# A change to a kernel

A Trainium2 kernel in raw Bass. Each change is traced through the code before it is run; then its result is given, and at the end why.

## The inputs

From the reference program:

~~~python
D_MODEL = 1024
BATCH = 1
SEQ = 512
DEPTH = 1
DEC_BATCH = 1
DEC_SEQ = 32
PAST_LEN = 512
CHUNK = 64
GDN_HEADS = 8
GDN_DK = 128
GDN_DV = 128
GDN_DIM = GDN_HEADS * GDN_DK
GDN_VDIM = GDN_HEADS * GDN_DV
QKV_DIM = 2 * GDN_DIM + GDN_VDIM
CONV_W = 4
LRU_WIDTH = D_MODEL
LRU_BLOCKS = 8
LRU_BW = LRU_WIDTH // LRU_BLOCKS
LRU_C = 8.0
V_END = QKV_DIM
Z_END = V_END + GDN_VDIM
B_END = Z_END + GDN_HEADS
A_END = B_END + GDN_HEADS
LX_END = A_END + LRU_WIDTH
IN_DIM = LX_END + LRU_WIDTH
MIX_DIM = GDN_VDIM + LRU_WIDTH
N_EXPERTS = 64
TOP_K = 8
N_GROUPS = 8
TOPK_GROUPS = 4
EXPERT_FF = 256
SHARED_FF = 256
ROUTED_SCALE = 2.5
MOE_BLOCK = 128
DN_ALPHA = (2.0 * DEPTH) ** 0.25
DN_BETA = (8.0 * DEPTH) ** -0.25
LN_EPS = 1e-5
RMS_EPS = 1e-6
kernel_name = 'hybrid_gdn_rglru_moe_stream_step'
~~~

The reference program's inputs, by name, type and shape:

~~~text
x_prompt: float32 [1, 512, 1024]
x_sample: float32 [1, 32, 1024]
state_gdn_conv: float32 [1, 1, 3, 3072]
state_gdn: float32 [1, 1, 8, 128, 128]
state_lru_conv: float32 [1, 1, 3, 1024]
state_lru: float32 [1, 1, 1024]
w_in: float32 [1, 1024, 6160]
gdn_conv_w: float32 [1, 4, 3072]
gdn_a_log: float32 [1, 8]
gdn_dt_bias: float32 [1, 8]
gdn_norm_w: float32 [1, 128]
lru_conv_w: float32 [1, 4, 1024]
lru_conv_b: float32 [1, 1024]
lru_wa: float32 [1, 8, 128, 128]
lru_ba: float32 [1, 1024]
lru_wx: float32 [1, 8, 128, 128]
lru_bx: float32 [1, 1024]
lru_lambda: float32 [1, 1024]
w_out: float32 [1, 2048, 1024]
ln1_g: float32 [1, 1024]
ln1_b: float32 [1, 1024]
router_w: float32 [1, 1024, 64]
router_bias: float32 [1, 64]
exp_w_gate: float32 [1, 64, 1024, 256]
exp_w_up: float32 [1, 64, 1024, 256]
exp_w_down: float32 [1, 64, 256, 1024]
sh_w_gate: float32 [1, 1024, 256]
sh_w_up: float32 [1, 1024, 256]
sh_w_down: float32 [1, 256, 1024]
ln2_g: float32 [1, 1024]
ln2_b: float32 [1, 1024]
~~~

## The kernel

This version passes the check below. Parts that the changes do not touch are left out, as marked.

~~~python
import functools
from contextlib import ExitStack
import numpy as np
import concourse.bass as bass
from concourse import mybir
F32 = mybir.dt.float32
BF16 = mybir.dt.bfloat16
I32 = mybir.dt.int32
U32 = mybir.dt.uint32
F32R = mybir.dt.float32r
ALU = mybir.AluOpType
ACT = mybir.ActivationFunctionType
AX = mybir.AxisListType
P = 128
D = 1024
SEQ = 512
DEC = 32
H = 8
DC = D // P
TILES = SEQ // P
# ... lines 21 to 27 left out
TW = S0 + DEC + 1
# ... lines 29 to 35 left out
FF = 256
FC = FF // P
# ... lines 38 to 47 left out
LEVELS = 7
# ... lines 49 to 59 left out
for _name, _n in (("conv_w", 4 * 32), ("conv_b", 32), ("hist", 3 * 32), ("h0", DC), ("lam", DC), ("gate_b", 2 * DC),
                  ("dt", H), ("a_log", H), ("norm_w", 1), ("route_b", NE)):
# ... lines 62 to 73 left out
    def link(self, instruction):
        self.done(instruction).wait()
class Views:
    def __init__(self, tile, table):
        self.tile, self.table = tile, table
    def __call__(self, name, *dims):
        at, n = self.table[name]
        view = self.tile[:, at:at + n]
        if dims:
            names = [f"d{i}" for i in range(len(dims))]
            view = view.rearrange(f"p ({' '.join(names)}) -> p {' '.join(names)}", **dict(zip(names, dims)))
# ... lines 85 to 99 left out
class Memory:
    def __init__(self, nc, ctx):
        self.nc, self.ctx = nc, ctx
        self.consts = Views(self.sbuf(ctx, "consts", N_CONSTS), CONSTS)
        self.params = Views(self.sbuf(ctx, "params", N_PARAMS), PARAMS)
        self.routing = self.sbuf(ctx, "routing", ROUTING)
# ... lines 106 to 111 stand in the diff
        return ctx.enter_context(self.nc.sbuf_tensor(name, [P, words], dt))
    def mixed_rows(self, ctx):
# ... lines 114 to 119 stand in the diff
        self.delta_consts = Views(self.sbuf(ctx, "delta_consts", N_DELTA_CONSTS), DELTA_CONSTS)
    def shared_weights(self, ctx):
        self.wide = self.sbuf(ctx, "wide", 2 * DC * D)
        self.last_down = self.sbuf(ctx, "last_down", FC * D)
        self.w_gu = [self.carve(self.wide, i * W_GU, W_GU) for i in range(RAW)]
        self.w_dn = [self.carve(tile, at, FC, D) for tile, at in
                     ((self.wide, RAW * W_GU), (self.wide, RAW * W_GU + FC * D), (self.last_down, 0))]
        self.rows = [self.carve(self.zt, D * i, D) for i in range(ROWS)]
        self.rows_gathered = [ctx.enter_context(self.nc.semaphore(f"rows_gathered_{i}")) for i in range(ROWS)]
        self.gu_loaded, self.dn_loaded = ([ctx.enter_context(self.nc.semaphore(f"expert_{n}_loaded_{i}"))
                                           for i in range(RAW)] for n in ("gate_up", "down"))
    def carve(self, tile, at, *dims):
        n = int(np.prod(dims))
        view = tile[:, at:at + n]
        if len(dims) > 1:
            names = [f"d{i}" for i in range(len(dims))]
            view = view.rearrange(f"p ({' '.join(names)}) -> p {' '.join(names)}", **dict(zip(names, dims)))
        return view
def projection_stage(nc, mem, dram):
    with ExitStack() as ctx:
        def sem(name):
            return ctx.enter_context(nc.semaphore(name))
        C, PR = mem.consts, mem.params
# ... lines 143 to 149 stand in the diff
        t_r = take("rate", DC, TW)
        raw = [take(f"raw{i}", RW) for i in range(4)]
        conv = [take(f"conv{i}", TW) for i in range(2)]
        qkv = carve(mem.qkv, 0, NQ, TW)
        t_i, xc = qkv[:, 8:16, :], qkv[:, 16:24, :]
        zt = carve(mem.zt, 0, DC, TW)
        x_t, mult = zt, zt
# ... lines 157 to 162 left out
        small = ctx.enter_context(nc.sbuf_tensor("small", [P, 640], F32))
# ... lines 164 to 171 left out
        tails = ctx.enter_context(nc.sbuf_tensor("tails", [P, 32, 2 * GAP], F32))
        s_const, s_wba, s_gates = sem("consts_loaded"), sem("w_ba_loaded"), sem("gates_loaded")
        s_x = [sem("x_left_loaded"), sem("x_right_loaded")]
# ... lines 175 to 195 left out
        def _(sp):
# ... lines 197 to 204 left out
            for half in range(2):
                ks = slice(4 * half, 4 * half + 4)
                sp.dma_start(x_t[:, ks, :], dram["x_t"][:, ks, :]).then_inc(s_x[half], 16)
# ... lines 208 to 248 left out
        def project_ba(pe):
            pe.wait_ge(s_wba, 16)
            for k in range(DC):
                if k % 4 == 0:
                    pe.wait_ge(s_x[k // 4], 16)
# ... lines 254 to 300 left out
        def _(act):
            def split(m):
                if m < NCH:
                    act.wait_ge(s_win[m % 2], (m // 2 + 1) * 16)
                    nc.scalar.activation(w_hi[m % 2], w_raw[m % 2], ACT.Copy).then_inc(s_whi, 1)
# ... lines 306 to 311 left out
            def gate(b):
# ... lines 313 to 323 left out
            def square(b):
                act.wait_ge(s_a, b + 1)
                act.wait_ge(s_gated, b + 1)
                nc.scalar.activation(xc[:, b, :], t_r[:, b, :], ACT.Square).then_inc(s_sq, 1)
# ... lines 328 to 337 left out
            for k in range(DC):
                act.wait_ge(s_x[k // 4], 16)
# ... lines 340 to 385 left out
            for j in range(8):
                act.wait_ge(s_proj, 40 + j + 1)
                two_halves(j, halves(zt[:, j, :]), ACT.Silu).then_inc(s_psum, 1)
                split(42 + j)
        @block.vector
        def _(dve):
            steps = Steps(dve, s_v)
            def split(m):
                if m < NCH:
                    dve.wait_ge(s_whi, m + 1)
                    nc.vector.tensor_tensor(w_lo[m % 2], w_raw[m % 2], w_hi[m % 2], ALU.subtract).then_inc(s_wlo, 1)
# ... lines 397 to 425 left out
            def scan(b):
# ... lines 427 to 431 left out
                nc.vector.tensor_tensor_scan(out=mult[:, b, S0:TW], data0=t_r[:, b, S0:TW], data1=t_i[:, b, S0:TW],
                                             initial=PR("h0")[:, b:b + 1], op0=ALU.mult, op1=ALU.add).then_inc(s_lru, 1)
# ... lines 434 to 471 left out
            nc.vector.tensor_scalar(gate_half, PR("gate_b"), 0.5, None, ALU.mult).then_inc(s_softp, 1)
            valid = C("valid").unsqueeze(2).to_broadcast([P, TILES + 1, H])
# ... lines 474 to 503 left out
def token_tiles():
    return [(t, t * P, P, LEVELS, 0) for t in range(TILES)] + [(TILES, S0, DEC, 5, 1)]
def delta_rule_stage(nc, mem, dram, spent):
    with ExitStack() as ctx:
        def sem(name):
# ... lines 509 to 526 stand in the diff
        norm, row_f, ks_f, kd_f, qs_f = (
            [carve(small, 80 + 48 * buffer + at, n) for buffer in range(3)]
            for at, n in ((0, 2 * H), (16, H), (24, H), (32, H), (40, H)))
        few_work = mem.sbuf(ctx, "sample_work", 7 * H * DEC)
        lower_few, attn_few, x_inv_few, x_inv_t_few, joined_few, *row_mask_few = (
            carve(few_work, H * DEC * i, H, DEC) for i in range(7))
        state_rows = ((rhs, new, o_state, o, o_sq), (x_inv, joined, lower_t, decay, row_mask[0]))
        ident_b = ctx.enter_context(nc.sbuf_tensor("ident_bf16", [P, P], BF16))
        future_b = ctx.enter_context(nc.sbuf_tensor("future_bf16", [P, 4 * P], BF16))
        s_state, s_setup, s_egd = sem("state_loaded"), sem("masks_ready"), sem("decay_to_end_ready")
        s_sq, s_ss, s_ssr, s_root = sem("squares_ready"), sem("square_sums_ready"), sem("square_sums_read"), sem("roots_ready")
        s_mask = sem("masks_scaled")
        s_osq, s_rms, s_oroot, s_ors = sem("o_squared"), sem("o_square_sums_ready"), sem("o_root_ready"), sem("o_factor_ready")
        s_vt, s_kt = sem("v_transposed"), sem("k_transposed")
        s_vb, s_kd = sem("v_beta_ready"), sem("k_decayed_ready")
        s_norm, s_rg, s_grow, s_et = sem("factors_ready"), sem("decay_rows_ready"), sem("decay_sums_ready"), sem("decay_ready")
        s_kk, s_kq, s_u, s_at = sem("kk_ready"), sem("kq_ready"), sem("lower_ready"), sem("attention_ready")
        s_pa, s_p, s_px, s_x = sem("join_product"), sem("join_ready"), sem("join_applied"), sem("inverse_ready")
        s_ks, s_r, s_vn, s_vns = sem("k_state_ready"), sem("rhs_ready"), sem("new_values"), sem("new_values_read")
        s_os, s_osr, s_oa, s_o = sem("q_state_ready"), sem("q_state_read"), sem("attended"), sem("o_ready")
        s_su, s_s = sem("state_update"), sem("state_ready")
# ... lines 548 to 553 left out
        block = ctx.enter_context(nc.Block())
        groups = [(g, slice(4 * g, 4 * g + 4)) for g in range(2)]
        def in_bank(b, rows, width):
            return mem.bank[b][0:rows, :].rearrange("p (h i) -> p h i", h=4)[:, :, 0:width]
        def inverse_steps(t, level, g):
            return 2 * LEVELS * t + 2 * level + g + 1
        def mask_steps(t, level):
            return LEVELS * t + level + 1
        def turn(t):
            return (0, 2, 3, 4, 1)[t]
        def factor_set(t):
# ... lines 565 to 570 stand in the diff
            return x_inv_t[t % 2] if t < TILES else x_inv_t_few
        def attention(t):
            return attn_t[t % 2] if t < TILES else attn_few
        def few(b, part):
            return mem.bank[b][0:DEC, H * DEC * part:H * DEC * (part + 1)].rearrange("p (h i) -> p h i", h=H)
        eye_few = mem.consts("ident")[0:DEC, 0:DEC].unsqueeze(1).to_broadcast([DEC, H, DEC])
        levels_few = token_tiles()[TILES][3]
# ... lines 578 to 583 stand in the diff
            sp.dma_start(dram["states"][1], state[1]).then_inc(s_out, 16)
            sp.wait_ge(s_out, 32)
        tiles = token_tiles()
        @block.tensor
        def _(pe):
            def sums(t):
# ... lines 590 to 595 left out
                elif t >= 2:
                    pe.wait_ge(s_s, 2 * (t - 1))
                for j in range(2 * H):
                    last = nc.tensor.matmul(mem.bank[6][0:w, j:j + 1], squares[:, j, 0:w], C("ones")[:, 0:1],
                                            start=True, stop=True)
                last.then_inc(s_ss, 1)
            def columns(t):
                _, at, w, _, _ = tiles[t]
                return [qkv[:, 8 * i:8 * i + 8, at:at + w] for i in range(3)]
# ... lines 605 to 611 stand in the diff
                                                   columns(t)[which][:, 4 * g + h, :], C("ident"))
                    last.then_inc(done, 1)
            def decay_rows(t):
                w = tiles[t][2]
                pe.wait_ge(s_rg, turn(t) + 1)
                for g, hs in groups:
                    nc.tensor.matmul(in_bank(4 + g, w, w), C("ones")[0:w, 0:w], rg[0:w, hs, 0:w], start=True, stop=False)
                    nc.tensor.matmul(in_bank(4 + g, w, w), ident_b[0:w, 0:w],
                                     future_b[0:w, :].rearrange("p (h i) -> p h i", h=4)[:, :, 0:w],
                                     start=False, stop=True).then_inc(s_grow, 1)
            def with_k(t, which, first_bank, read, done):
                w = tiles[t][2]
                k, other = columns(t)[1], columns(t)[which]
                for g, hs in groups:
                    pe.wait_ge(read, 2 * t + g + 1)
                    for h in range(4):
                        last = nc.tensor.matmul(in_bank(first_bank + g, w, w)[:, h, :], k[:, 4 * g + h, :],
                                                other[:, 4 * g + h, :], start=True, stop=True)
                    last.then_inc(done, 1)
            def join_product(t, level):
                _, _, w, levels, _ = tiles[t]
                xt = x_inv_t[t % 2]
                for g, hs in groups:
                    if level:
                        pe.wait_ge(s_x, inverse_steps(t, level - 1, g))
# ... lines 637 to 639 left out
                    for h in range(4):
                        out, left = in_bank(4 + g, w, w)[:, h, :], lower_t[0:w, 4 * g + h, 0:w]
                        if level:
                            last = nc.tensor.matmul(out, left, x_inv[0:w, 4 * g + h, 0:w], start=True, stop=True)
                        else:
                            last = nc.tensor.transpose(out, left, C("ident")[0:w, 0:w])
                    last.then_inc(s_pa, 1)
            def join_applied(t, level):
                _, _, w, levels, _ = tiles[t]
                xt = x_inv_t[t % 2]
                for g, hs in groups:
                    pe.wait_ge(s_p, inverse_steps(t, level, g))
# ... lines 652 to 661 left out
                            last = nc.tensor.transpose(out, left, C("ident")[0:w, 0:w])
# ... lines 663 to 714 left out
            def on_state(t, which, done, read=None):
# ... lines 716 to 719 left out
                elif t:
                    pe.wait_ge(s_s, 2 * t)
                for g, hs in groups:
                    if read:
                        pe.wait_ge(read, 2 * t + g + 1)
                    for h in range(4):
                        last = nc.tensor.matmul(in_bank(state_bank(t) + g, w, P)[:, h, :], left[:, 4 * g + h, :],
                                                state[stream][:, 4 * g + h, :], start=True, stop=True)
                    last.then_inc(done, 1)
            def k_state(t):
# ... lines 730 to 734 left out
                else:
                    pe.wait_ge(s_p, inverse_steps(TILES - 1, LEVELS - 1, 1))
                on_state(t, 1, s_ks)
            def new_values(t):
                w = tiles[t][2]
                for g, hs in groups:
                    pe.wait_ge(s_r, 2 * t + g + 1)
                    for h in range(4):
                        last = nc.tensor.matmul(in_bank(state_bank(t) + g, w, P)[:, h, :],
                                                inverse_t(t)[0:w, 4 * g + h, 0:w], of_state(t)[0][0:w, 4 * g + h, :], start=True, stop=True)
# ... lines 745 to 747 left out
            def attend(t):
                w = tiles[t][2]
                for g, hs in groups:
                    pe.wait_ge(s_osr, 2 * t + g + 1)
                    for h in range(4):
                        last = nc.tensor.matmul(in_bank(state_bank(t) + g, w, P)[:, h, :],
                                                attention(t)[0:w, 4 * g + h, 0:w], of_state(t)[1][0:w, 4 * g + h, :], start=True, stop=True)
                    last.then_inc(s_oa, 1)
            def update(t):
                w = tiles[t][2]
                for g, hs in groups:
                    pe.wait_ge(s_o, 2 * t + g + 1)
                    for h in range(4):
                        last = nc.tensor.matmul(in_bank(state_bank(t) + g, P, P)[:, h, :],
                                                k_dec[t % 2][0:w, 4 * g + h, :], of_state(t)[1][0:w, 4 * g + h, :], start=True, stop=True)
                    last.then_inc(s_su, 1)
            def transpose_o(t):
                w = tiles[t][2]
# ... lines 766 to 776 stand in the diff
            for t in range(TILES):
                transposed(t, 2, 0, s_vt)
                if t:
# ... lines 780 to 786 left out
                with_k(t, 1, 0, s_vb, s_kk)
                if t:
                    q_state(t - 1)
                with_k(t, 0, 2, s_kd, s_kq)
                if t:
                    attend(t - 1)
                for level in range(LEVELS):
# ... lines 794 to 801 left out
                    if t and level == 1:
                        update(t - 1)
# ... lines 804 to 806 left out
                    if t and level == LEVELS - 1:
# ... lines 808 to 812 left out
            for part in (new_values, q_state, attend, update, transpose_o):
                part(TILES - 1)
                part(TILES)
        @block.scalar
        def _(act):
            def square(t):
                _, at, w, _, _ = tiles[t]
                if turn(t):
                    act.wait_ge(s_ss, turn(t))
                nc.scalar.activation(squares[:, :, 0:w], qkv[:, 0:2 * H, at:at + w], ACT.Square).then_inc(s_sq, 1)
# ... lines 823 to 826 left out
            def v_and_k(t):
                w = tiles[t][2]
                for g, hs in groups:
                    act.wait_ge(s_vt, 2 * t + g + 1)
                    for h in range(4):
                        last = nc.scalar.activation(v_beta[t % 2][0:w, 4 * g + h, :], in_bank(g, w, P)[:, h, :], ACT.Copy,
                                                    scale=beta[0:w, t, 4 * g + h:4 * g + h + 1])
                    last.then_inc(s_vb, 1)
                act.wait_ge(s_norm, turn(t) + 1)
                for g, hs in groups:
                    act.wait_ge(s_kt, 2 * t + g + 1)
                    for h in range(4):
                        last = nc.scalar.activation(k_dec[t % 2][0:w, 4 * g + h, :], in_bank(2 + g, w, P)[:, h, :],
                                                    ACT.Copy, scale=kd_f[factor_set(t)][0:w, 4 * g + h:4 * g + h + 1])
                    last.then_inc(s_kd, 1)
            def decays(t):
                w = tiles[t][2]
                for g, hs in groups:
# ... lines 845 to 847 left out
                    for h in range(4):
                        rows = in_bank(4 + g, w, w)[:, h, :] if t < TILES else few(6, 0)[:, 4 * g + h, :]
# ... lines 850 to 852 left out
            def read_new(t):
                w = tiles[t][2]
                for g, hs in groups:
# ... lines 856 to 858 left out
                    nc.scalar.activation(of_state(t)[1][0:w, hs, :], in_bank(state_bank(t) + g, w, P), ACT.Copy)\
                        .then_inc(s_vns, 1)
            def read_q_state(t):
                w = tiles[t][2]
                for g, hs in groups:
                    act.wait_ge(s_os, 2 * t + g + 1)
                    if 0 < t < TILES:
                        act.wait_ge(s_o, 2 * t)
                    for h in range(4):
                        n = 4 * g + h
                        last = nc.scalar.activation(of_state(t)[2][0:w, n, :], in_bank(state_bank(t) + g, w, P)[:, h, :],
                                                    ACT.Copy, scale=qs_f[factor_set(t)][0:w, n:n + 1])
                    last.then_inc(s_osr, 1)
            def o_root(t):
# ... lines 873 to 878 stand in the diff
            root(0)
            square(TILES)
            for t in range(TILES):
# ... lines 882 to 885 left out
                if t:
                    read_new(t - 1)
                    read_q_state(t - 1)
# ... lines 889 to 891 left out
                    square(t + 1)
                if t:
                    o_root(t - 1)
# ... lines 895 to 901 stand in the diff
        def _(pool):
            pool.sem_clear(spent)
            def scale_masks(t, *of):
                _, _, w, levels, _ = tiles[t]
                pool.wait_ge(s_norm, turn(t) + 1)
                for level in of:
                    if level >= levels:
                        break
                    if mask_steps(t, level) > 2:
                        pool.wait_ge(s_p, inverse_steps(t, level - 2, 1) if level >= 2 else
                                     inverse_steps(t - 1, tiles[t - 1][3] - (2 - level), 1))
                    mask = mem.delta_consts("masks")[0:w, P * level:P * level + w]
                    pool.tensor_tensor(row_mask[mask_steps(t, level) % 2][0:w, :, 0:w], mask.unsqueeze(1).to_broadcast([w, H, w]),
                                       row_f[factor_set(t)][0:w].unsqueeze(2).to_broadcast([w, H, w]), ALU.mult)\
                        .then_inc(s_mask, 1)
            def square_o(t):
                w = tiles[t][2]
                pool.wait_ge(s_o, 2 * t + 2)
                pool.tensor_tensor(o_sq[0:w], o[0:w], o[0:w], ALU.mult).then_inc(s_osq, 1)
            def scale_o(t):
# ... lines 922 to 925 left out
            def log_decays(t):
# ... lines 927 to 929 left out
                pool.tensor_tensor(rg[0:w, :, 0:w], C("tri")[0:w, 0:w].unsqueeze(1).to_broadcast([w, H, w]),
# ... lines 931 to 941 left out
            for t in range(TILES):
                scale_masks(t, 0, 1)
                if t:
                    square_o(t - 1)
# ... lines 946 to 958 left out
        def _(dve):
            steps = Steps(dve, s_v)
            def read_sums(t):
                w = tiles[t][2]
                dve.wait_ge(s_ss, turn(t) + 1)
# ... lines 964 to 976 left out
            def k_state_read(t):
                w = tiles[t][2]
                for g, hs in groups:
                    dve.wait_ge(s_ks, 2 * t + g + 1)
                    dve.wait_ge(s_vb, 2 * t + g + 1)
# ... lines 982 to 1024 left out
            def while_joining(t, level):
# ... lines 1026 to 1035 left out
                if t and level == 5:
                    o_factor(t - 1)
                if t < TILES - 1 and level == 6:
                    factors(t + 1)
            def join(t, level):
                _, _, w, levels, _ = tiles[t]
                xt = x_inv_t[t % 2]
                eye = C("ident")[0:w, 0:w].unsqueeze(1).to_broadcast([w, 4, w])
                dve.wait_ge(s_mask, mask_steps(t, level))
                for g, hs in groups:
                    dve.wait_ge(s_pa, inverse_steps(t, level, g))
                    nc.vector.tensor_tensor(joined[0:w, hs, 0:w], in_bank(4 + g, w, w),
                                            row_mask[mask_steps(t, level) % 2][0:w, hs, 0:w], ALU.mult).then_inc(s_p, 1)
                while_joining(t, level)
                for g, hs in groups:
                    if not level:
                        dve.wait_ge(s_p, inverse_steps(t, level, g))
                        nc.vector.tensor_tensor(x_inv[0:w, hs, 0:w], eye, joined[0:w, hs, 0:w], ALU.subtract)
                    dve.wait_ge(s_px, inverse_steps(t, level, g))
                    if 0 < level < levels - 1:
                        nc.vector.tensor_tensor(x_inv[0:w, hs, 0:w], x_inv[0:w, hs, 0:w], in_bank(g, w, w),
                                                ALU.subtract)
                    nc.vector.tensor_tensor(xt[0:w, hs, 0:w], xt[0:w, hs, 0:w] if level else eye,
                                            in_bank(2 + g, w, w), ALU.subtract).then_inc(s_x, 1)
            def output(t, g):
                w = tiles[t][2]
                dve.wait_ge(s_oa, 2 * t + g + 1)
                dve.wait_ge(s_osr, 2 * t + g + 1)
                if 0 < t < TILES:
                    dve.wait_ge(s_ot, 2 * t)
                for h in range(4):
                    n = 4 * g + h
                    last = nc.vector.scalar_tensor_tensor(of_state(t)[3][0:w, n, :],
                                                          in_bank(state_bank(t) + g, w, P)[:, h, :],
                                                          norm[factor_set(t)][0:w, n:n + 1], of_state(t)[2][0:w, n, :],
                                                          ALU.mult, ALU.add)
                last.then_inc(s_o, 1)
            def update(t, g):
                stream = tiles[t][4]
                dve.wait_ge(s_su, 2 * t + g + 1)
                for h in range(4):
                    n = 4 * g + h
                    last = nc.vector.scalar_tensor_tensor(state[stream][:, n, :], state[stream][:, n, :],
                                                          egl[:, t, n:n + 1], in_bank(state_bank(t) + g, P, P)[:, h, :],
                                                          ALU.mult, ALU.add)
# ... lines 1081 to 1092 stand in the diff
                w, i = tiles[t][2], t // TILES
                dve.wait_ge(s_oroot, t + 1)
                inverse_root(nc, steps, o_rs[i][0:w], o_a[i][0:w], o_b[i][0:w], o_sum[i][0:w])
                if t < TILES - 1:
                    dve.sem_inc(s_ors, 1)
            def scale_o(t):
                w, out = tiles[t][2], of_state(t)[3]
                nc.vector.tensor_tensor(out[0:w], out[0:w], o_rs[t // TILES][0:w].unsqueeze(2).to_broadcast([w, H, P]),
                                        ALU.mult).then_inc(s_on, 1)
            def gate(t):
# ... lines 1103 to 1109 stand in the diff
            nc.vector.tensor_copy(future_b[:, :].rearrange("p (h i) -> p h i", h=4),
                                  mem.delta_consts("future").unsqueeze(1).to_broadcast([P, 4, P]))
            nc.vector.tensor_tensor(egd, gtot, gsum, ALU.subtract).then_inc(s_setup, 1)
# ... lines 1113 to 1116 left out
            for t in range(TILES):
# ... lines 1118 to 1121 left out
                for level in range(LEVELS):
# ... lines 1123 to 1125 left out
                        if level == levels_few - 1:
                            read_sums(1)
                if t:
# ... lines 1129 to 1144 stand in the diff
RAW = 3
Y_ROWS = 3
ROWS = 3
HALF_GU = W_GU // 2
def load_expert(sp, mem, dram, b):
    i = b % RAW
    expert = dram["w_exp"][b]
    sp.dma_start(mem.w_gu[i], expert[:, 0:W_GU]).then_inc(mem.gu_loaded[i], 16)
    sp.dma_start(mem.w_dn[i], expert[:, W_GU:W_EXP].rearrange("p (c n) -> p c n", c=FC)).then_inc(mem.dn_loaded[i], 16)
def read_tokens(pool, dram, into, index):
    return pool.indirect_dma_start(out=into, out_offset=None, in_=dram["h1"],
                                   in_offset=bass.IndirectOffsetOnAxis(ap=index, axis=0),
                                   bounds_check=T - 1, oob_is_err=False)
class Routing:
    def __init__(self, mem):
        at = 0
        def take(*dims):
            nonlocal at
            view = mem.carve(mem.routing, at, *dims)
            at += int(np.prod(dims))
            return view
        self.chosen = mem.carve(mem.chosen, 0, TILES + 1, NE)
        self.ids = mem.carve(mem.ids, 0, NE, 4)
        self.extra_expert, self.extra_chunk = (take(P).bitcast(I32) for _ in range(2))
        self.n_extra = take(2).bitcast(I32)
        self.count, self.n, self.upto, self.first, self.begun = (take(NE) for _ in range(5))
        self.over = take(NE, TILES)
        self.extra_col = take(2)
def layer_norm(nc, steps, x, stats, gain, bias):
    for i in range(2):
        last = nc.vector.bn_stats(stats[:, 6 * i:6 * i + 6], x[:, 512 * i:512 * i + 512])
# ... lines 1176 to 1181 left out
W_OUT_PARTS = (0, 1, 2, 4, DC)
GROUPS = ((2, 3, 4), (0, 1))
ORDER = (2, 3, 4, 0, 1)
def mixing_stage(nc, mem, dram, route, spent, ctx, work):
    def sem(name):
        return ctx.enter_context(nc.semaphore(name))
    C, PR = mem.consts, mem.params
    carve = mem.carve
    zt = carve(mem.zt, 0, DC, TW)
    lru = carve(mem.lru, 0, DC, TW)
    w_out = carve(mem.wide, 0, DC, 2 * DC, P)
    n_work = 22912
    keep, work = work, mem.sbuf(work, "mixing_work", n_work)
    at = 0
    def take(*dims):
        nonlocal at
        view = carve(work, at, *dims)
        at += int(np.prod(dims))
        return view
    w_gu, h1_t, ln = take(DC, 2 * FF), take(DC, TW), take(2, D)
    w_dn, w_router = take(FC, D), take(DC, NE)
    mixed = h1_t
    act_g, hidden_t = [take(TW - 2 * P) for _ in range(2)], take(FC, TW)
    stats, biased, masked = take(32), take(NE), take(NE)
    scores = [take(NE) for _ in range(2)]
    best, group, group_best, group_f = take(NG, 8), take(NG), take(NG), take(NG)
    group_i, top_i = take(8).bitcast(U32), take(8).bitcast(U32)
    group_eq, group_on, penalty, top_v, total = take(NG, TOPG), take(NG), take(NG), take(8), take(2)
    expert, weight, rank = take(TOPK), take(TOPK), take(TOPK)
    hot, hot_s = take(TOPK, NE), take(TOPK, NE)
    entry_f = take(TILES + 1, TOPK, 4)
    entry = entry_f.bitcast(U32)
    dest = take(TILES + 1, TOPK).bitcast(U32)
    h1 = [take(D) for _ in range(TILES + 1)]
    assert at <= n_work
    before_b, ones_b = (keep.enter_context(nc.sbuf_tensor(n, [P, P], BF16)) for n in ("before_bf16", "ones_bf16"))
    s_w = [sem(f"w_out_loaded_{i}") for i in range(4)]
    s_sh, s_ln = sem("shared_loaded"), sem("norm_loaded")
    s_x = [sem(f"x_loaded_{t}") for t in range(TILES + 1)]
# ... lines 1221 to 1230 left out
    tiles = token_tiles()
# ... lines 1232 to 1235 left out
    def down_pair(i):
        return (4, 0, 4, 2, 4)[i]
    def sync(sp):
# ... lines 1239 to 1245 stand in the diff
        sp.dma_start(w_router, dram["w_router"]).then_inc(s_sh, 16)
        load_x(ORDER[1])
        n_gu = DC * 2 * FF
        sp.dma_start(w_gu, dram["w_sh"][:, 0:n_gu].rearrange("p (k n) -> p k n", k=DC)).then_inc(s_sh, 16)
        sp.dma_start(w_dn, dram["w_sh"][:, n_gu:].rearrange("p (k n) -> p k n", k=FC)).then_inc(s_sh, 16)
# ... lines 1251 to 1259 left out
        for b in range(RAW):
# ... lines 1261 to 1263 left out
        for i, t in enumerate(ORDER):
# ... lines 1265 to 1267 left out
    def tensor(pe):
        def mix(g, d, fs):
            n, cols = DC * g + d, group_columns(g)
            if fs[0] == 0:
# ... lines 1272 to 1278 stand in the diff
                                        start=(f == 0), stop=(f == 2 * DC - 1))
            if fs[-1] == 2 * DC - 1:
                last.then_inc(s_mix, 1)
        def turn_mixed(i):
            t, w = ORDER[i], tiles[ORDER[i]][2]
# ... lines 1284 to 1286 left out
            for d in range(DC):
                last = nc.tensor.transpose(mem.bank[2 + d // 4][0:w, P * (d % 4):P * (d % 4) + P],
                                           mixed[:, d, columns(t)], C("ident"))
            last.then_inc(s_turned, 1)
        def turn_h1(i):
# ... lines 1292 to 1295 left out
            for k in range(DC):
                last = nc.tensor.transpose(mem.bank[4 + k // 4][:, P * (k % 4):P * (k % 4) + w],
                                           h1[t][0:w, P * k:P * k + P], C("ident")[0:w, 0:w])
# ... lines 1299 to 1318 left out
        def shared_up(u, part):
            g, c = u // FC, u % FC
            cols = group_columns(g)
            if part == 0:
# ... lines 1323 to 1334 left out
        def shared_down(i):
            t, w = ORDER[i], tiles[ORDER[i]][2]
            pe.wait_ge(s_hid, (FC, 2 * FC - 1, FC, 2 * FC, 2 * FC)[i])
# ... lines 1338 to 1406 left out
    def scalar(act, split_first):
        def copy_mixed(n):
            g, d = n // DC, n % DC
            cols = group_columns(g)
# ... lines 1411 to 1427 left out
        def gate(u):
            cols = group_columns(u // FC)
# ... lines 1430 to 1432 left out
            nc.scalar.activation(act_g[u % 2][:, 0:cols.stop - cols.start],
                                 mem.bank[2 * (u % 2)][:, 0:cols.stop - cols.start], ACT.Silu).then_inc(s_g, 1)
# ... lines 1435 to 1456 left out
        act.wait_ge(s_gu, 4 * FC)
        for q in range(4):
            split_first(q)
    def vector(dve, split_first):
        steps = Steps(dve, s_v)
        nc.vector.tensor_copy(before_b[:, :], C("before"))
# ... lines 1463 to 1513 left out
        def normalise(i):
            t, w = ORDER[i], tiles[ORDER[i]][2]
            dve.wait_ge(s_x[t], 16)
# ... lines 1517 to 1523 left out
        def shared_hidden(u):
            cols = group_columns(u // FC)
# ... lines 1526 to 1610 left out
def expert_stage(nc, mem, dram, route, ctx, mixed):
    def sem(name):
        return ctx.enter_context(nc.semaphore(name))
    C = mem.consts
    carve = mem.carve
    def take(name, *dims, dt=F32):
        return carve(mem.sbuf(ctx, name, int(np.prod(dims)), dt), 0, *dims)
# ... lines 1618 to 1676 left out
    def sync(sp):
        for b in range(RAW - 2, NE):
            if RAW <= b + 2 < NE:
                sp.wait_ge(s_wlo, splits(b + 2 - RAW))
                sp.dma_start(w_gu[(b + 2) % RAW], dram["w_exp"][b + 2, :, 0:W_GU]).then_inc(s_gu_w[(b + 2) % RAW], 16)
            if b >= RAW:
                sp.wait_ge(s_dn1, b - RAW + 1)
                sp.dma_start(w_dn[b % RAW], dram["w_exp"][b, :, W_GU:W_EXP].rearrange("p (c n) -> p c n", c=FC))\
                    .then_inc(s_dn_w[b % RAW], 16)
        def extra(i):
# ... lines 1687 to 1694 left out
            sp.dma_start(w_gu[0], expert[:, 0:W_GU]).then_inc(s_xload, 16)
            sp.dma_start(w_dn[0], expert[:, W_GU:W_EXP].rearrange("p (c n) -> p c n", c=FC)).then_inc(s_xload, 16)
# ... lines 1697 to 1732 left out
    def tensor(pe):
# ... lines 1734 to 1742 left out
                    last = nc.tensor.transpose(mem.bank[h][:, P * k:P * k + P], rows[b % ROWS][:, at:at + P], C("ident"))
# ... lines 1744 to 1765 left out
                last = nc.tensor.transpose(mem.bank[6][:, P * c:P * c + P], hidden[:, P * c:P * c + P], C("ident"))
            last.then_inc(s_hdt, 1)
        def down(b):
            pe.wait_ge(s_hdr, b + 1)
            pe.wait_ge(s_dn_w[b % RAW], 16 * (b // RAW + 1))
# ... lines 1771 to 1793 left out
                    last = nc.tensor.transpose(mem.bank[h][:, P * k:P * k + P], rows[0][:, at:at + P], C("ident"))
# ... lines 1795 to 1804 left out
                last = nc.tensor.transpose(mem.bank[6][:, P * c:P * c + P], hidden[:, P * c:P * c + P], C("ident"))
# ... lines 1806 to 1814 left out
    def scalar(act):
        def split(b, u):
            if b >= NE:
                return
            if u == 0:
                act.wait_ge(s_gu_w[b % RAW], 16 * (b // RAW + 1))
                if b >= 2:
                    act.wait_ge(s_gu, b - 1)
            nc.scalar.activation(half(w_hi[b % 2], u), half(w_gu[b % RAW], u), ACT.Copy).then_inc(s_whi, 1)
# ... lines 1824 to 1866 left out
    def vector(dve):
# ... lines 1868 to 1907 left out
        def extra(i):
# ... lines 1909 to 1917 left out
            nc.vector.tensor_scalar(y[0][:, 512:D], mem.bank[5][:, :], extra_weight, None, ALU.mult).then_inc(s_xy1, 1)
# ... lines 1919 to 1947 left out
def combine_stage(nc, mem, dram, route):
    with ExitStack() as ctx:
        def sem(name):
            return ctx.enter_context(nc.semaphore(name))
        def take(name, *dims):
            return mem.carve(mem.sbuf(ctx, name, int(np.prod(dims))), 0, *dims)
        C = mem.consts
# ... lines 1955 to 1960 left out
        tiles = token_tiles()
# ... lines 1962 to 1973 left out
        def wait_piece(engine, n, j):
            if j in pieces[n]:
                engine.wait_ge(s_got[n][pieces[n].index(j)], 16)
# ... lines 1977 to 2016 left out
                        last = nc.tensor.matmul(mem.bank[2 * (n % 4) + c][0:w, :], C("ident")[0:w, 0:w],
                                                got[n % n_got][0:w, j, 512 * c:512 * c + 512],
                                                start=(j == 0), stop=(j == by_tensor[n] - 1))
                last.then_inc(s_sum, 1)
        @block.scalar
        def _(act):
            for n, (_, _, w, _, _) in enumerate(order):
                st = stats[n][0:w]
                act.wait_ge(s_var, n + 1)
                nc.scalar.activation(st[:, 17:18], st[:, 13:14], ACT.Sqrt, bias=C("ln_eps")[0:w]).then_inc(s_dev, 1)
# ... lines 2027 to 2069 left out
        dram = dict(dram, h1=nc.dram_tensor("h1_rows", (T, D), F32, kind="Internal").ap(),
                    residual=nc.dram_tensor("residual_rows", (T, D), F32, kind="Internal").ap(),
                    slots=nc.dram_tensor("slot_table", (RANKS * NE, 4), U32, kind="Internal").ap(),
                    expert_rows=nc.dram_tensor("expert_rows", (T * TOPK, D), F32, kind="Internal").ap())
        mem = Memory(nc, ctx)
# ... lines 2075 to 2088 left out
        at, n = table[name]
# ... lines 2090 to 2159 left out
    dram = {}
    for name, a in ins.items():
        dram[name] = nc.dram_tensor(f"in_{name}", a.shape, mybir.dt.from_np(a.dtype), kind="ExternalInput").ap()
    for name, shape in outs.items():
        dram[name] = nc.dram_tensor(f"out_{name}", shape, F32, kind="ExternalOutput").ap()
    build(nc, dram)
    got = run_bass_kernel_spmd(nc, [{f"in_{k}": v for k, v in ins.items()}], core_ids=[0]).results[0]
    y, tails, states, last = (got[f"out_{n}"] for n in outs)
# ... lines 2168 to 2174 left out
~~~

## The check

Each version is built for the chip and then run in the instruction-level simulator with its race detector on. The run must end, and the outputs must be finite and agree with the reference within bounds. A version can fail by a data race, a semaphore race, a deadlock, NaN or inf, wrong values, a read of memory that it has not written, or a refusal by the build. The simulator fills memory that was never written with NaN and refuses most reads of bytes that still belong to an earlier tile.

## Change 1, to the kernel above

~~~diff
--- before.py
+++ after.py
@@ -106,6 +106,7 @@
         self.chosen = self.sbuf(ctx, "chosen", (TILES + 1) * NE, BF16)
         self.passed = ctx.enter_context(nc.semaphore("waits_passed"))
         self.ids = self.sbuf(ctx, "slot_ids", NE * 4, U32)
+        self.w_out_begun = ctx.enter_context(nc.semaphore("w_out_first_loaded"))
         self.cleared = ctx.enter_context(nc.semaphore("table_cleared"))
         self.bank = [ctx.enter_context(nc.psum_tensor(f"bank{i}", [P, 512], F32)) for i in range(8)]
     def sbuf(self, ctx, name, words, dt=F32):
@@ -114,6 +115,7 @@
         self.zt = self.sbuf(ctx, "zt", DC * TW)
         self.lru = self.sbuf(ctx, "lru", DC * TW)
     def delta_inputs(self, ctx):
+        self.w_out_first = self.sbuf(ctx, "w_out_first", 2 * DC * P)
         self.qkv = self.sbuf(ctx, "qkv", NQ * TW)
         self.decay = self.sbuf(ctx, "decay", 8 * (TILES + 1) * H)
         self.states = self.sbuf(ctx, "states", 2 * H * P)
@@ -143,7 +145,7 @@
         carve = mem.carve
         def take(name, *dims, dt=F32):
             return carve(mem.sbuf(ctx, name, int(np.prod(dims)), dt), 0, *dims)
-        w_raw = [take(f"w_raw{i}", DC, P) for i in range(2)]
+        w_raw = [carve(mem.w_out_first, DC * P * i, DC, P) for i in range(2)]
         w_hi = [take(f"w_hi{i}", DC, P, dt=F32R) for i in range(2)]
         w_lo = [take(f"w_lo{i}", DC, P, dt=F32R) for i in range(2)]
         x_hi, x_lo = take("x_hi", DC, TW, dt=F32R), take("x_lo", DC, TW, dt=F32R)
@@ -509,18 +511,18 @@
             return ctx.enter_context(nc.semaphore(name))
         C, PR = mem.consts, mem.params
         carve = mem.carve
-        work = mem.sbuf(ctx, "delta_work", 22 * H * P)
+        work = mem.sbuf(ctx, "delta_work", 20 * H * P)
         qkv = carve(mem.qkv, 0, NQ, TW)
         zt = carve(mem.zt, 0, DC, TW)
         state = [carve(mem.states, H * P * i, H, P) for i in range(2)]
         n_d = (TILES + 1) * H
         beta, g_, gsum, gneg, eg, egl, egd, gtot = (carve(mem.decay, n_d * i, TILES + 1, H) for i in range(8))
-        squares = carve(work, 0, 2 * H, P)
+        squares = carve(mem.w_out_first, 0, 2 * H, P)
         rg, decay, lower_t, x_inv, joined, rhs, new, o_state, o, o_sq = (
-            carve(work, 2 * H * P + H * P * i, H, P) for i in range(10))
+            carve(work, H * P * i, H, P) for i in range(10))
         attn_t, x_inv_t, v_beta, k_dec = (
-            [carve(work, 12 * H * P + H * P * (2 * i + parity), H, P) for parity in range(2)] for i in range(4))
-        row_mask = [carve(work, 20 * H * P + H * P * i, H, P) for i in range(2)]
+            [carve(work, 10 * H * P + H * P * (2 * i + parity), H, P) for parity in range(2)] for i in range(4))
+        row_mask = [carve(work, 18 * H * P + H * P * i, H, P) for i in range(2)]
         small = ctx.enter_context(nc.sbuf_tensor("factors", [P, 256], F32))
         norm_a, norm_b, norm_c = (carve(small, 16 * i, 2 * H) for i in range(3))
         o_sum, o_a, o_b, o_rs = ([carve(small, at + 8 * i, H) for at in (48, 224)] for i in range(4))
@@ -565,6 +567,8 @@
             return t % 2 if t < TILES else 2
         def state_bank(t):
             return 6 if t < TILES else 4
+        def out_bank(t):
+            return (6, 0, 2)[max(t - TILES + 2, 0)]
         def of_state(t):
             return state_rows[t // TILES]
         def inverse_t(t):
@@ -578,6 +582,8 @@
         @block.sync
         def _(sp):
             sp.dma_start(state[1], dram["state"]).then_inc(s_state, 16)
+            sp.wait_ge(s_ss, TILES + 1)
+            sp.dma_start(mem.carve(mem.w_out_first, 0, 2 * DC, P), dram["w_out"][:, 0]).then_inc(mem.w_out_begun, 16)
             sp.wait_ge(s_s, 2 * TILES)
             sp.dma_start(dram["states"][0], state[0]).then_inc(s_out, 16)
             sp.wait_ge(s_s, 2 * TILES + 2)
@@ -605,7 +611,7 @@
             def transposed(t, which, first_bank, done):
                 w = tiles[t][2]
                 if t:
-                    pe.wait_ge(s_x, inverse_steps(t - 1, tiles[t - 1][3] - 1, 1))
+                    pe.wait_ge(s_x, inverse_steps(t - 1, LEVELS - 1 if first_bank else LEVELS - 2, 1))
                 for g, hs in groups:
                     for h in range(4):
                         last = nc.tensor.transpose(in_bank(first_bank + g, w, P)[:, h, :],
@@ -766,11 +772,15 @@
                 pe.wait_ge(s_on, t + 1)
                 if t + 2 < TILES:
                     pe.wait_ge(s_ssr, turn(t + 2) + 1)
+                if t >= TILES - 1:
+                    pe.wait_ge(s_vb, 2 * TILES + 2)
+                    pe.wait_ge(s_kd, 2 * TILES + 2)
                 for g, hs in groups:
-                    pe.wait_ge(s_s, 2 * t + g + 1)
+                    if t < TILES - 1:
+                        pe.wait_ge(s_s, 2 * t + g + 1)
                     for h in range(4):
-                        last = nc.tensor.transpose(in_bank(state_bank(t) + g, P, w)[:, h, :], of_state(t)[3][0:w, 4 * g + h, :],
-                                                   C("ident")[0:w, 0:w])
+                        last = nc.tensor.transpose(in_bank(out_bank(t) + g, P, w)[:, h, :],
+                                                   of_state(t)[3][0:w, 4 * g + h, :], C("ident")[0:w, 0:w])
                     last.then_inc(s_ot, 1)
             pe.wait_ge(s_setup, 1)
             sums(0)
@@ -873,6 +883,10 @@
                 w = tiles[t][2]
                 act.wait_ge(s_rms, t + 1)
                 nc.scalar.activation(o_b[t // TILES][0:w], o_a[t // TILES][0:w], ACT.Sqrt).then_inc(s_oroot, 1)
+            def square_o(t):
+                w = tiles[t][2]
+                act.wait_ge(s_o, 2 * t + 2)
+                nc.scalar.activation(of_state(t)[4][0:w], of_state(t)[3][0:w], ACT.Square).then_inc(s_osq, 1)
             act.wait_ge(s_setup, 1)
             nc.scalar.activation(egd, egd, ACT.Exp).then_inc(s_egd, 1)
             square(0)
@@ -895,7 +909,7 @@
                 if t < TILES - 1:
                     root(t + 1)
             v_and_k(TILES)
-            for part in (read_new, read_q_state, o_root):
+            for part in (read_new, read_q_state, square_o, o_root):
                 part(TILES - 1)
                 part(TILES)
         @block.gpsimd
@@ -1081,12 +1095,8 @@
                 last.then_inc(s_s, 1)
             def o_mean_square(t):
                 w, i = tiles[t][2], t // TILES
-                out, squared = of_state(t)[3], of_state(t)[4]
-                if t < TILES - 1:
-                    dve.wait_ge(s_osq, t + 1)
-                else:
-                    dve.wait_ge(s_o, 2 * t + 2)
-                    steps.link(nc.vector.tensor_tensor(squared[0:w], out[0:w], out[0:w], ALU.mult))
+                squared = of_state(t)[4]
+                dve.wait_ge(s_osq, t + 1)
                 steps.link(nc.vector.tensor_reduce(o_sum[i][0:w], squared[0:w], AX.X, ALU.add))
                 nc.vector.tensor_scalar(o_a[i][0:w], o_sum[i][0:w], 1.0 / P, RMS_EPS, ALU.mult, ALU.add).then_inc(s_rms, 1)
             def o_factor(t):
@@ -1103,7 +1113,7 @@
                 _, at, w, _, _ = tiles[t]
                 for g, hs in groups:
                     dve.wait_ge(s_ot, 2 * t + g + 1)
-                    nc.vector.scalar_tensor_tensor(zt[:, hs, at:at + w], in_bank(state_bank(t) + g, P, w), PR("norm_w"),
+                    nc.vector.scalar_tensor_tensor(zt[:, hs, at:at + w], in_bank(out_bank(t) + g, P, w), PR("norm_w"),
                                                    zt[:, hs, at:at + w], ALU.mult, ALU.mult).then_inc(s_otr, 1)
             nc.vector.memset(state[0], 0.0)
             nc.vector.tensor_copy(ident_b[:, :], C("ident"))
@@ -1129,16 +1139,13 @@
                     gate(t - 1)
             k_state_read(TILES - 1)
             k_state_read(TILES)
-            for t in (TILES - 1, TILES):
-                for g in range(2):
-                    output(t, g)
-                o_mean_square(t)
-            for t in (TILES - 1, TILES):
-                for g in range(2):
-                    update(t, g)
-            for part in (o_factor, scale_o, gate):
-                part(TILES - 1)
-                part(TILES)
+            for part in (output, o_mean_square, o_factor, scale_o, update, gate):
+                for t in (TILES - 1, TILES):
+                    if part in (output, update):
+                        part(t, 0)
+                        part(t, 1)
+                    else:
+                        part(t)
     return spent_here
 W_GU = DC * 2 * FF
 W_EXP = W_GU + FC * D
@@ -1239,7 +1246,7 @@
         def load_x(t):
             w = tiles[t][2]
             sp.dma_start(h1[t][0:w], dram["x_rows"][P * t:P * t + w, :]).then_inc(s_x[t], 16)
-        for i, (a, b) in enumerate(zip(W_OUT_PARTS, W_OUT_PARTS[1:])):
+        for i, (a, b) in list(enumerate(zip(W_OUT_PARTS, W_OUT_PARTS[1:])))[1:]:
             sp.dma_start(w_out[:, a:b], dram["w_out"][:, a:b]).then_inc(s_w[i], 16)
         load_x(ORDER[0])
         sp.dma_start(ln, dram["norms"][:, 0:2, :]).then_inc(s_ln, 16)
@@ -1272,7 +1279,7 @@
                 if n >= 2:
                     pe.wait_ge(s_copied, n - 1)
                 if g == 0 and d in W_OUT_PARTS:
-                    pe.wait_ge(s_w[W_OUT_PARTS.index(d)], 16)
+                    pe.wait_ge(s_w[W_OUT_PARTS.index(d)] if d else mem.w_out_begun, 16)
             for f in fs:
                 last = nc.tensor.matmul(mem.bank[d % 2][:, 0:cols.stop - cols.start], w_out[:, d, f, :],
                                         (zt if f < DC else lru)[:, f % DC, cols],
~~~

### Trace

1. Hunks in order.
- Memory: new semaphore `w_out_begun`.
- `delta_inputs`: new SBUF tensor `w_out_first`, 2*8*128 = 2048 words, allocated first.
- Projection: `w_raw` becomes two 1024-word views of `w_out_first`.
- Delta work: 22 to 20 units of 1024 words; `squares` moves to `w_out_first`; other views shift.
- `out_bank(t)`: 6, or 0 for t=3, or 2 for t=4.
- Sync: waits `s_ss` >= 5, loads `w_out[:,0]` into `w_out_first`, increments `w_out_begun`.
- `transposed`: weaker `s_x` wait when `first_bank` is 0.
- `transpose_o`: new waits on `s_vb`, `s_kd`; `s_s` wait only for t<3; output in `out_bank`.
- Scalar: `square_o` added for t=3,4.
- Vector: its own squaring removed, `gate` reads `out_bank`, tail reordered.
- Mixing: the sync loop skips part 0; tensor waits `w_out_begun` for d=0.

2. Sizes. Ten arrays fill units 0 to 9, the eight paired arrays 10 to 17, `row_mask` 18 and 19: exactly 20. `squares` is 16*128 = 2048 words, filling `w_out_first`. `w_raw` is 2*8*128 = 2048. The added 2048 words are taken back in both stages, so neither stage grows by its own views.

3. Can the early DMA overwrite `squares` still in use? `turn` gives 0,2,3,4,1 for t=0..4, so the last `square` is t=3, and it waits `s_ss` >= 4. Each `sums` increments `s_ss` once on its last matmul. Value 5 therefore means the fifth `sums` has finished reading, and no later `square` exists. The TensorE page states that matmuls complete in program order. The DMA at `sp.wait_ge(s_ss, TILES + 1)` is ordered behind all five. The projection's `w_raw` users belong to an earlier stage, whose splits must have consumed them to produce the `qkv` being squared. Closed.

4. Is `transposed(t, 2, 0)` safe with the level-5 wait? It writes banks 0 and 1 for V. In `join`, banks `g` are read only under `0 < level < levels - 1`, so for LEVELS=7 the last read is level 5. The read precedes the `xt` subtraction that carries `.then_inc(s_x, 1)` for that group. The wait uses g=1: for t=1 it is 2*5+1+1 = 12, covering both groups. Level 6 reads only banks 2 and 3, and the K transpose into those keeps the level-6 wait, 14. The level-6 tensor writes are partly left out; they share the tensor queue with the transposes. Closed as far as printed.

5. `transpose_o` at the tail. t=3 writes banks 0,1 and t=4 writes banks 2,3. Their last Scalar readers are `v_and_k(TILES)`, with `s_vb` and `s_kd` reaching 2*4+2 = 10 there. Both waits are exactly 10. The join reads of t=3 by Vector precede its `s_on` increments at 4 and 5. Tile 3's update stays in banks 6,7 and tile 4's in 4,5, so dropping the `s_s` wait leaves different banks. `gate` reads the same `out_bank` after `s_ot` 2t+g+1, i.e. 7,8 and 9,10. Closed.

6. Squaring moved to Scalar. The loop `square_o(t - 1)` on GpSimd makes `s_osq` increments for t=0,1,2; Scalar makes 4 and 5. Could Scalar's increment fill an earlier count? `square_o(3)` waits `s_o` >= 8, from `output(3)` in the Vector tail, after the loop's `o_mean_square(2)`, whose call line is left out. On the printed counts, value 3 was consumed first.
For t=4 the square goes to `row_mask[0]`. Its last mask use is step 28 (28 % 2 = 0), `join(3,6)`, earlier on Vector than `output(4)`, whose count 10 Scalar awaits. The input is `o` or `decay`; `scale_o` overwrites it only after `s_oroot`, which Scalar signals after the square and after the mean square. Activation Square with SBUF operands of 1024 fp32 elements per partition is legal. Closed.

7. Tail cycle? Vector runs output 3,4; mean square 3,4; factor 3,4; scale 3,4; update 3,4; gate 3,4. Scalar runs both `square_o` before both `o_root`. `square_o(4)` needs `s_o` 10, reached before Vector's first `s_osq` wait. Tensor issues both updates on `s_o` alone before waiting `s_on`. Vector's updates need `s_su`, already issued by then; gates need `s_ot`, whose waits are `s_on`, `s_vb` and `s_kd`, all earlier. No cycle.

8. Mixing, d=0. The writer is
`sp.dma_start(mem.carve(mem.w_out_first, 0, 2 * DC, P), dram["w_out"][:, 0])`.
The reader is the matmul with `w_out[:, d, f, :]`, where `w_out = carve(mem.wide, 0, DC, 2 * DC, P)`. At d=0 it reads words 0 to 2047 of tensor `wide`. `wide` is made by a separate call, `self.wide = self.sbuf(ctx, "wide", 2 * DC * D)`.
Who writes those words as `wide` before the read? The loop over `W_OUT_PARTS` is now `[1:]`, so its first load is `w_out[:, 1:2]`, words 2048 onward. `load_expert` fills `wide` with expert weights, not with part 0 of `w_out`. No printed line writes `w_out[:, 0]` through `wide`.

9. Could the two names be the same bytes? `w_out_first` stands first in `delta_inputs`, which suggests that closing that context and opening `shared_weights` should put `wide` at the same address. The lines giving those calls are left out. If the addresses coincide, the 2048-word layout matches d=0 exactly and `w_out_begun` >= 16 proves that the data landed. Yet the bytes were written as the earlier tensor `w_out_first` and no write as `wide` replaced them. The stated check refuses most reads of bytes that still belong to an earlier tile. If the addresses differ, the words are unwritten by any part-0 load. Either way the d=0 matmul reads bytes no write under `wide` produced. The semaphore orders time, not ownership, so the suspicion does not close.

10. `w_out_begun`: one DMA adds 16, one wait for 16, and it sits in the outer memory context, so the `spent` clear of an earlier stage's list need not hold it; the list's lines are left out. Parts d=1,2,4 keep `s_w[1..3]` through `W_OUT_PARTS.index(d)`. Closed on the printed lines.

11. Weighing. The delta-stage moves (banks, `s_osq`, tail order) close on their counts. What remains is the handover from `w_out_first` to `wide`, met by the first mixing matmul at g=0, d=0 on every schedule. It is forecast to be refused as a read of memory holding another tensor's data. The residual chance of passing is that the aliasing is accepted.

Verdict before the run: it reads memory that it has not written, or goes out of bounds (chance of passing: 27 in 100).

### Result

The version read memory that it had not written, or went out of bounds.

~~~text
RuntimeError: Attempt to read data for sbuf tensor wide (id: 38) accessed memory that's potentially conflicting with
  - w_out_first (line 113, 
~~~

## Trying a fix

Steps 8 and 9 found this fault. The refused tensor `wide` (id 38) is read by the d=0 mixing matmul; `w_out_first`, made through `sbuf` at line 113, is the conflicting tensor. The message is cut after that line number.

~~~diff
--- before.py
+++ after.py
@@ -115,6 +115,6 @@
         self.zt = self.sbuf(ctx, "zt", DC * TW)
         self.lru = self.sbuf(ctx, "lru", DC * TW)
+        self.w_out_first = self.sbuf(ctx, "w_out_first", 2 * DC * P)
     def delta_inputs(self, ctx):
-        self.w_out_first = self.sbuf(ctx, "w_out_first", 2 * DC * P)
         self.qkv = self.sbuf(ctx, "qkv", NQ * TW)
         self.decay = self.sbuf(ctx, "decay", 8 * (TILES + 1) * H)
@@ -123,5 +123,5 @@
     def shared_weights(self, ctx):
         self.wide = self.sbuf(ctx, "wide", 2 * DC * D)
-        self.last_down = self.sbuf(ctx, "last_down", FC * D)
+        self.last_down = self.w_out_first
         self.w_gu = [self.carve(self.wide, i * W_GU, W_GU) for i in range(RAW)]
         self.w_dn = [self.carve(tile, at, FC, D) for tile, at in
@@ -1198,4 +1198,5 @@
     lru = carve(mem.lru, 0, DC, TW)
     w_out = carve(mem.wide, 0, DC, 2 * DC, P)
+    w_first = carve(mem.w_out_first, 0, 2 * DC, P)
     n_work = 22912
     keep, work = work, mem.sbuf(work, "mixing_work", n_work)
@@ -1282,5 +1283,6 @@
                     pe.wait_ge(s_w[W_OUT_PARTS.index(d)] if d else mem.w_out_begun, 16)
             for f in fs:
-                last = nc.tensor.matmul(mem.bank[d % 2][:, 0:cols.stop - cols.start], w_out[:, d, f, :],
+                last = nc.tensor.matmul(mem.bank[d % 2][:, 0:cols.stop - cols.start],
+                                        w_out[:, d, f, :] if d else w_first[:, f, :],
                                         (zt if f < DC else lru)[:, f % DC, cols],
                                         start=(f == 0), stop=(f == 2 * DC - 1))
~~~

The early load and the d=0 matmul now name one tensor, which lives beside `zt`. It later serves as `last_down`: 2*8*128 = 2*1024 = 2048 words, so the stages likely keep their totals. Expert 2's down load follows expert 0's, which overwrites part 6 in `wide` and so likely waits past d=0. The left-out context lifetimes, and a fault hidden behind the first, are the remaining risks. Chance of passing: 77 in 100.

The patched version passed the check.

The run confirms that part 0 may be loaded and read as `w_out_first`, and that the tensor's longer life fits; it was not run on a chip. This cures the fault and keeps the early load. It gives up a separate `last_down`: expert 2's down load now reuses part 0's bytes. The forecast's order for that load rests on left-out waits, as its "likely" says; the run reported no race there. No hunk was tested alone.

## Why change 1 failed

The deciding rule is the check's own: most reads of bytes still belonging to an earlier tile through a later one are refused, and the d=0 matmul's read is among them. `w_out_begun` orders the load before the matmul but does not change the owner. Before the change, the full loop over `W_OUT_PARTS` wrote part 0 through `wide` itself, and the d=0 matmul waited `s_w[0]`, so writer and reader used one tensor.

The Trainium skill's page on SBUF describes an operand as one start address with steps and counts, so equal start addresses would give right bytes if nothing else wrote them in between; those addresses are not printed, so harm is unclear and not run.

The trace in hindsight. The forecast was right. Step 9 decided it, on the write list of step 8: the bytes were "written as the earlier tensor `w_out_first` and no write as `wide` replaced them". Two sentences are too wide, and neither bears on the verdict. Step 4 says that level 6 "reads only banks 2 and 3", but `join` also reads banks 4 and 5 at every level through `in_bank(4 + g, w, w)`; the sentence holds only among banks 0 to 3. Step 3 says that the splits must have consumed `w_raw` to produce `qkv`, but eight projections feed `zt` instead, so `qkv` does not show that their splits had finished. The scalar engine passes `act.wait_ge(s_proj, 40 + j + 1)` for all eight before its first square, but whether those waits or the stage boundary cover the splits rests on left-out lines.

The result settles that the tensors overlap, which step 9 had left open, but not that their starts are equal. Steps 3, 4, 6, 9 and 10 lean partly on left-out lines. The patched version leaves the delta stage's banks, `s_osq` and tail order as the change set them, so those closures agree with its simulator run.

To carry over. When a prefetch fills a buffer allocated under one name for a later stage that reads through another, check that one live tensor spans both write and read; for most reads a semaphore and a matching layout do not satisfy this checker.
